# A change to a kernel

A Trainium2 kernel in Tile for eight cores. Each change is traced through the code before it is run; then its result is given, and at the end why.

## The inputs

From the reference program:

~~~python
D_MODEL = 1024
BATCH = 1
SEQ = 2048
DEPTH = 2
CTX_LEN = 256
GRID_W = 64
Q_BLOCK = 128
ROPE_THETA = 10000.0
EPS = 1e-6
MLA_HEADS = 6
MLA_Q_RANK = 256
MLA_KV_RANK = 128
MLA_NOPE = 64
MLA_ROPE = 32
MLA_V = 64
MLA_WIDTH = MLA_HEADS * MLA_V
GQA_HEADS = 6
GQA_KV_HEADS = 2
GQA_HEAD_DIM = 64
GQA_WIDTH = GQA_HEADS * GQA_HEAD_DIM
CONV_CH = 256
CONV_K = 31
MIX_WIDTH = MLA_WIDTH + GQA_WIDTH + CONV_CH
L_MLA_KV = 0
L_MLA_KR = L_MLA_KV + MLA_KV_RANK
L_GQA_K = L_MLA_KR + MLA_ROPE
L_GQA_V = L_GQA_K + GQA_KV_HEADS * GQA_HEAD_DIM
KV_COLS = L_GQA_V + GQA_KV_HEADS * GQA_HEAD_DIM
OFF_MLA_Q = 0
OFF_KV = OFF_MLA_Q + MLA_Q_RANK
OFF_GQA_Q = OFF_KV + KV_COLS
OFF_CONV = OFF_GQA_Q + GQA_WIDTH
OFF_GATE = OFF_CONV + 2 * CONV_CH
IN_COLS = OFF_GATE + MIX_WIDTH
kernel_name = "hybrid_mla_gqa_conformer_dit"
_drawn_inputs = setup_float32
def setup_float32(seed: int = 0) -> dict:
    key = jax.random.key(0)
    ks = jax.random.split(key, 24)
    f32 = jnp.float32
    nrm = lambda k, shape, s: jax.random.normal(k, shape, f32) * s
    L, D = DEPTH, D_MODEL
    return {
        'x': nrm(ks[0], (BATCH, SEQ, D), 1.0),
        'c': nrm(ks[1], (BATCH, D), 1.0),
        'ctx': nrm(ks[2], (BATCH, CTX_LEN, D), 1.0),
        'c_ctx': nrm(ks[3], (D,), 1.0),
        'norm_w': 1.0 + nrm(ks[4], (L, D), 0.05),
        'w_mod': nrm(ks[5], (L, D, 3 * D), 0.5 * D ** -0.5),
        'b_mod': nrm(ks[6], (L, 3 * D), 0.02),
        'w_in': nrm(ks[7], (L, D, IN_COLS), D ** -0.5),
        'mla_q_norm': 1.0 + nrm(ks[8], (L, MLA_Q_RANK), 0.05),
        'mla_w_uq': nrm(ks[9], (L, MLA_Q_RANK, MLA_HEADS * (MLA_NOPE + MLA_ROPE)), MLA_Q_RANK ** -0.5),
        'mla_kv_norm': 1.0 + nrm(ks[10], (L, MLA_KV_RANK), 0.05),
        'mla_w_ukv': nrm(ks[11], (L, MLA_KV_RANK, MLA_HEADS * (MLA_NOPE + MLA_V)), MLA_KV_RANK ** -0.5),
        'gqa_q_norm': 1.0 + nrm(ks[12], (L, GQA_HEAD_DIM), 0.05),
        'gqa_k_norm': 1.0 + nrm(ks[13], (L, GQA_HEAD_DIM), 0.05),
        'conv_dw_w': nrm(ks[14], (L, CONV_K, CONV_CH), CONV_K ** -0.5),
        'conv_dw_b': nrm(ks[15], (L, CONV_CH), 0.02),
        'conv_ln_w': 1.0 + nrm(ks[16], (L, CONV_CH), 0.05),
        'conv_ln_b': nrm(ks[17], (L, CONV_CH), 0.02),
        'conv_pw_w': nrm(ks[18], (L, CONV_CH, CONV_CH), CONV_CH ** -0.5),
        'conv_pw_b': nrm(ks[19], (L, CONV_CH), 0.02),
        'w_out': nrm(ks[20], (L, MIX_WIDTH, D), MIX_WIDTH ** -0.5),
        'final_norm_w': 1.0 + nrm(ks[21], (D,), 0.05),
    }
def setup_float32(seed=0):
    import zlib
    import numpy as np
    out = dict(_drawn_inputs(seed))
    spreads = {}
    factors = {'ctx': 8.0,
     'c_ctx': 7.48,
     'norm_w': 8.0,
     'b_mod': 6.087,
     'mla_q_norm': 8.0,
     'mla_w_uq': 4.122,
     'mla_kv_norm': 8.0,
     'gqa_q_norm': 8.0,
     'gqa_k_norm': 8.0,
     'conv_dw_b': 8.0,
     'conv_ln_w': 8.0,
     'conv_ln_b': 8.0,
     'conv_pw_b': 8.0}
    for name, (base, spread) in spreads.items():
        noise = np.random.default_rng([zlib.crc32(name.encode()), seed]).standard_normal(out[name].shape)
        drawn = base * np.exp(spread * noise) if base else spread * noise
        out[name] = __import__('jax').numpy.asarray(drawn.astype(out[name].dtype))
    for name, factor in factors.items():
        out[name] = (out[name] * factor).astype(out[name].dtype)
    return out
def setup_inputs():
    return {k: jnp.asarray(v).astype(jnp.bfloat16) for k, v in setup_float32(0).items()}
~~~

## The kernel

This version passes the check below. Parts that the changes do not touch are left out, as marked.

~~~python
import numpy as np
import concourse.bass as bass
from concourse import mybir
from concourse.masks import make_identity
from concourse.replica_groups import get_cc_xor_peer_info
F32, F16, BF16 = mybir.dt.float32, mybir.dt.float16, mybir.dt.bfloat16
AF, ALU, AX = mybir.ActivationFunctionType, mybir.AluOpType, mybir.AxisListType
ALL = ("core_a", "core_b", "hbm")
GROUPS = [list(range(8))]
EPS = 1e-6
KONE = 64.0
def input_shard_spec():
# ... lines 13 to 36 left out
TILES = [(0, 128), (128, 128), (256, 32)]
def kernel(tc, ins, outs):
    nc = tc.nc
    out = outs[0]
    V, S, P, T, SY = nc.vector, nc.scalar, nc.gpsimd, nc.tensor, nc.sync
    pid = nc.partition_id()
    from contextlib import ExitStack
    es = ExitStack()
    with es:
        cst = es.enter_context(tc.sbuf_pool(name="cst", bufs=1))
        wp = es.enter_context(tc.sbuf_pool(name="wp", bufs=1))
        st = es.enter_context(tc.sbuf_pool(name="st", bufs=2))
        kp = es.enter_context(tc.sbuf_pool(name="kp", bufs=1))
        dr = es.enter_context(tc.tile_pool(name="dr", bufs=1, space=bass.MemoryType.DRAM))
        pp = es.enter_context(tc.psum_pool(name="pp", bufs=2))
        cnt = [0]
        def ps_mm(dtype=F32, free=512):
            cnt[0] += 1
            return pp.tile([128, free], dtype, name=f"mm{cnt[0]}", tag="mm", bufs=3)
        def ps_st():
            cnt[0] += 1
            return pp.tile([128, 512], F32, name=f"st{cnt[0]}", tag="st", bufs=3)
        def ps_o(dtype=F32, free=512):
            cnt[0] += 1
            return pp.tile([128, free], dtype, name=f"po{cnt[0]}", tag="po", bufs=2)
        SLOT = {}
        for nm in ("xhat", "xb0", "xb1", "xb2", "gb0", "gb1"):
# ... lines 64 to 69 stand in the diff
            SLOT[nm] = ("A", 4608, 5)
        def stage():
            t = stile([128, 2048], F16, "stg")
            return [t[:, q * 768:(q + 1) * 768].rearrange("p (h d) -> p h d", h=6) for q in range(2)]
        SLOT["stg"] = SLOT["diag"] = ("big4", 4096, 3)
        def stile(shape, dtype, tag, bufs=None):
            cnt[0] += 1
            if tag in SLOT:
                slot, size, bufs = SLOT[tag]
                es_ = mybir.dt.size(dtype)
                free = int(np.prod(shape[1:]))
                t = st.tile([128, size // es_], dtype, name=f"{tag}{cnt[0]}", tag=slot, bufs=bufs)
                v = t[0:shape[0], 0:free]
                if len(shape) == 3:
                    v = v.rearrange("p (a b) -> p a b", b=shape[2])
                return v
            return st.tile(shape, dtype, name=f"{tag}{cnt[0]}", tag=tag, bufs=bufs)
        id32 = cst.tile([128, 128], F32, name="id32")
        id16 = cst.tile([128, 128], F16, name="id16")
        idb = cst.tile([128, 128], BF16, name="idb")
        make_identity(nc, id32[:])
        V.tensor_copy(id16[:], id32[:])
        V.tensor_copy(idb[:], id32[:])
        mhalf = cst.tile([128, 16], F32, name="mhalf")
        V.memset(mhalf[:], -0.5)
        vecc = cst.tile([16, 128], BF16, name="vecc")
        S.dma_start(out=vecc[0:8, :], in_=ins["c"][:, :].flatten().rearrange("(r p) -> r p", p=128))
        S.dma_start(out=vecc[8:16, :], in_=ins["c_ctx"][:].rearrange("(r p) -> r p", p=128))
        vec = cst.tile([86, 128], BF16, name="vec")
        row = {}
        at = 0
        for nm, n in (("norm_w", 16), ("b_mod", 48), ("mla_q_norm", 4),
# ... lines 102 to 104 left out
            S.dma_start(out=vec[at:at + n, :], in_=flat.rearrange("(r p) -> r p", p=128))
            row[nm] = at
            at += n
        dww = cst.tile([124, 128], BF16, name="dww")
        S.dma_start(out=dww[:], in_=ins["conv_dw_w"][:, :, :].flatten().rearrange("(r p) -> r p", p=128))
        wmt = wp.tile([128, 8, 1024], BF16, name="wmt", tag="w_out", bufs=1)
        wm = [wmt[:].rearrange("p a b -> p (a b)")[:, l * 3072:(l + 1) * 3072].rearrange("p (k n) -> p k n", k=8) for l in range(2)]
        for l in range(2):
            SY.dma_start(out=wm[l], in_=ins["w_mod"][l, :, :].rearrange("(k p) n -> p k n", p=128))
        x = [cst.tile([n, 1024], F32, name=f"x{i}") for i, (o, n) in enumerate(TILES)]
        xb = [stile([n, 1024], BF16, f"xb{i}", bufs=1) for i, (o, n) in enumerate(TILES)]
        SY.dma_start(out=xb[0][:], in_=ins["x"][0, 0:128, :])
        SY.dma_start(out=xb[1][:], in_=ins["x"][0, 128:256, :])
        SY.dma_start(out=xb[2][:], in_=ins["ctx"][0, :, :])
        WG = ((256, 672), (0, 256), (672, 1056), (1056, 1184, 1312, 1440), (1184, 1312, 1440, 1568),
              (1568, 1952), (1952, 2336), (2336, 2592))
        def load_weights(l, gate=None, first=0):
            src = ins["w_in"][l, :, :].rearrange("(k p) n -> p k n", p=128)
            wmap, wv = {}, []
# ... lines 124 to 130 stand in the diff
                    else:
                        w = wp.tile([128, 8, 416], BF16, name=f"w{l}_{gi}", tag="w_in", bufs=3)
                    at_ = 0
                    if gate is not None and gi >= first:
                        V.tensor_copy(w[:, 0, 0:1], gate)
                    for a, b in zip(g[::2], g[1::2]):
                        SY.dma_start(out=w[:, :, at_:at_ + b - a], in_=src[:, :, a:b])
                        wmap[a, b] = (w, at_ - a)
                        at_ += b - a
# ... lines 140 to 145 left out
            uq = wp.tile([128, 2, 576], BF16, name=f"uq{l}", tag="uq", bufs=1)
            SY.dma_start(out=uq[:], in_=ins["mla_w_uq"][l, :, :].rearrange("(k p) n -> p k n", p=128))
            ukv = wp.tile([128, 768], BF16, name=f"ukv{l}", tag="ukv", bufs=1)
            SY.dma_start(out=ukv[:], in_=ins["mla_w_ukv"][l, :, :])
            load_in((1, 2, 3, 4, 5, 6, 7))
            pw = wp.tile([128, 2, 256], BF16, name=f"pw{l}", tag="pw", bufs=2)
            SY.dma_start(out=pw[:], in_=ins["conv_pw_w"][l, :, :].rearrange("(k p) n -> p k n", p=128))
            return get, uq, ukv, pw
        def load_wout(l):
            wo = wp.tile([128, 8, 1024], BF16, name=f"wo{l}", tag="w_out", bufs=1)
            SY.dma_start(out=wo[:], in_=ins["w_out"][l, :, :].rearrange("(k p) n -> p k n", p=128))
# ... lines 157 to 159 left out
        P.dma_start(out=rope[:], in_=rtab[bass.ds(pid * 3, 3), :, :].rearrange("t p f -> p t f"))
# ... lines 161 to 206 left out
        wts = load_weights(0, modR[:, 0, 0:1], 1)
        MB = cst.tile([128, 24, 2, 2], F32, name="MB")
# ... lines 209 to 212 left out
        G = cst.tile([128, 2, 2, 8], F32, name="G")
# ... lines 214 to 218 left out
        def gate_bcast(l, s):
            gb = stile([128, 1024], F32, f"gb{s}", bufs=1)
            for hh in range(2):
                pg = ps_mm()
                for j in range(4):
                    gc = stile([128, 128], F32, "gcol")
                    V.tensor_copy(gc[:], MB[:, 16 + hh * 4 + j, l, s:s + 1].broadcast_to([128, 128]))
                    T.matmul(pg[:, j * 128:(j + 1) * 128], gc[:], id32[:], start=True, stop=True)
                S.copy(gb[:, hh * 512:(hh + 1) * 512], pg[:])
            return gb
        def rstd_of(ss, n, w, scale):
            ms = stile([128, 8], F32, "ms")
            rs = stile([128, 8], F32, "rs", bufs=6)
            P.tensor_scalar(ms[0:n, 0:w], ss, scale, EPS, op0=ALU.mult, op1=ALU.add)
            P.tensor_tensor(rs[0:n, 0:w], ms[0:n, 0:w], mhalf[0:n, 0:w], op=ALU.pow)
            return rs[0:n, 0:w]
        KB = [kp.tile([128, 8, 288], F16, name=f"kb{i}", tag=f"kb{i}", bufs=1) for i in range(6)]
        KCB = [kp.tile([128, 2, 8, 16], F16, name=f"kcb{i}") for i in range(6)]
        def init_kb():
            for i in (0, 1, 4, 2, 5, 3):
                for t in (KCB[i], KB[i]):
                    V.tensor_copy(t[96:128].rearrange("p a b -> p (a b)")[:, 0:1] if t is KB[i] else t[96:128, 0, 0, 0:1],
                                  modR[96:128, 0, 0:1])
                    P.memset(t[96:128], KONE if i < 4 else 0.0)
        kbn = [0, 0]
        negX = [cst.tile([128, 97], F16, name=f"negX{i}") for i in range(4)]
        for z in negX:
            P.memset(z[:], 0.0)
# ... lines 247 to 284 stand in the diff
                gw = gqw[:, j, l, :]
                for i in range(3):
                    V.scalar_tensor_tensor(tab[:, i, 0, :], rope[:, i, 64:128], f, gw, op0=ALU.mult, op1=ALU.mult)
                    sv = rope[:, i, 128:192].rearrange("p (a h f) -> p a h f", a=2, h=2)
                    gv = gw.rearrange("p (a h f) -> p a h f", a=2, h=2)
                    ov = tab[:, i, 1, :].rearrange("p (a h f) -> p a h f", a=2, h=2)
                    for q in range(2):
                        V.scalar_tensor_tensor(ov[:, :, q, :], sv[:, :, q, :], f, gv[:, :, 1 - q, :],
                                               op0=ALU.mult, op1=ALU.mult)
            def do_rope(src, n, nh, d, ct, stb, tag):
# ... lines 295 to 298 left out
                V.tensor_tensor(Av, src, ctb, op=ALU.mult)
                f = d // 4
                sv = src.rearrange("p h (a q f) -> p h a q f", a=2, q=2)
                bv = B[0:n, 0:nh, 0:d].rearrange("p h (a q f) -> p h a q f", a=2, q=2)
                tv = stb.rearrange("p (a q f) -> p a q f", a=2, q=2)
                for q in range(2):
                    V.tensor_tensor(bv[:, :, :, q, :], sv[:, :, :, 1 - q, :],
                                    tv[:, :, q, :].unsqueeze(1).broadcast_to([n, nh, 2, f]), op=ALU.mult)
                V.tensor_tensor(Av, Av, Bv, op=ALU.add)
                return Av
            def inproj(ps, o, n, a, b, k_parts):
                for k in range(8):
# ... lines 311 to 321 stand in the diff
                c32 = stile([128, 2, 128], F32, "c32")
                chi = stile([128, 2, 128], F16, "chi", bufs=3)
                clo = stile([128, 2, 128], F16, "clo", bufs=3) if hilo else None
                for j in range(nk):
                    gcol = VT[:, grow + j:grow + j + 1]
                    V.tensor_scalar(c32[:, j, 0:n], pt[:, j * n:(j + 1) * n], gcol, gscale, op0=ALU.mult, op1=ALU.mult)
                S.copy(chi[:, 0:nk, 0:n], c32[:, 0:nk, 0:n])
                if hilo:
                    V.tensor_tensor(clo[:, 0:nk, 0:n], c32[:, 0:nk, 0:n], chi[:, 0:nk, 0:n], op=ALU.subtract)
                res.extend([chi, clo][0:parts])
                yield
            def split(dst, src, sl, eng=V):
                S.copy(dst[0][sl], src)
                if hilo:
                    eng.tensor_tensor(dst[1][sl], src, dst[0][sl], op=ALU.subtract)
# ... lines 337 to 348 stand in the diff
                        try:
# ... lines 350 to 356 stand in the diff
            P.memset(VS[:, :, :, 64:65], 1.0)
            P.memset(VCt[:, :, 64:65], 1.0)
            def kv_chain(i):
                o, n = TILES[i]
                ps = ps_mm()
                inproj(ps[0:n, 0:416], o, n, 256, 672, parts)
                kv = stile([128, 416], F32, "kv")
                S.copy(kv[0:n, :], ps[0:n, 0:416])
                yield
                sq = stile([128, 416], F32, "sq")
                ss = stile([128, 8], F32, "kss", bufs=3)
                S.activation(sq[0:n, 0:128], kv[0:n, 0:128], AF.Square, accum_out=ss[0:n, 0:1])
                S.activation(sq[0:n, 160:288], kv[0:n, 160:288], AF.Square)
                V.tensor_reduce(ss[0:n, 1:3], sq[0:n, 160:288].rearrange("p (g d) -> p g d", g=2), axis=AX.X, op=ALU.add)
                V.tensor_scalar(ss[0:n, 1:3], ss[0:n, 1:3], 2.0, None, op0=ALU.mult)
                rs = rstd_of(ss[0:n, 0:3], n, 3, 1.0 / 128)
                yield
                ct = []
                yield from normT(kv[0:n, 0:128], n, 1, rs[:, 0:1], row["mla_kv_norm"] + l, 1.0, ct)
                pks = []
                for g in range(2):
                    pk = ps_mm()
                    for q in range(parts):
                        T.matmul(pk[0:n, 0:384], ct[q][:, 0, 0:n], ukv[:, g * 384:(g + 1) * 384], start=(q == 0), stop=(q == parts - 1))
                    pks.append(pk[0:n, 0:384].rearrange("p (h d) -> p h d", h=3))
                vdst = VS[:, i, :, :] if i < 2 else VCt[:]
                stg = stage()
                for g in range(2):
                    split(stg, pks[g][:, :, 0:64], (slice(0, n), slice(g * 3, g * 3 + 3), slice(0, 64)))
                    S.copy(vdst[:, g * 3:g * 3 + 3, 0:64], pks[g][:, :, 64:128])
                P.tensor_copy(vdst[:, 6:8, 0:64], kv[0:n, 288:416].rearrange("p (g d) -> p g d", g=2))
# ... lines 388 to 394 stand in the diff
                    P.memset(stg[q][0:n, 0:2, 64:96], 0.0)
                gk = stile([128, 2, 64], F32, "gk")
                V.tensor_tensor(gk[0:n], kv[0:n, 160:288].rearrange("p (g d) -> p g d", g=2),
                                rs[:, 1:3].unsqueeze(2).broadcast_to([n, 2, 64]), op=ALU.mult)
# ... lines 399 to 424 stand in the diff
                qb = stile([128, 640], F32, "qb")
                for a, b, w0 in ((0, 256, 0), (256, 640, 416)):
                    ps = ps_st()
                    inproj(ps[0:n, 0:b - a], o, n, a + w0, b + w0, parts)
                    S.copy(qb[0:n, a:b], ps[0:n, 0:b - a])
                yield
                sq = stile([128, 640], F32, "sqq", bufs=1)
                ss = stile([128, 8], F32, "kss", bufs=3)
                S.activation(sq[0:n, 0:256], qb[0:n, 0:256], AF.Square, accum_out=ss[0:n, 0:1])
                S.activation(sq[0:n, 256:640], qb[0:n, 256:640], AF.Square)
                V.tensor_reduce(ss[0:n, 1:7], sq[0:n, 256:640].rearrange("p (g d) -> p g d", g=6), axis=AX.X, op=ALU.add)
                V.tensor_scalar(ss[0:n, 1:7], ss[0:n, 1:7], 4.0, None, op0=ALU.mult)
                rs = rstd_of(ss[0:n, 0:7], n, 7, 1.0 / 256)
                yield
                ct = []
                yield from normT(qb[0:n, 0:256], n, 2, rs[:, 0:1], row["mla_q_norm"] + 2 * l, 96.0 ** -0.5, ct)
                q32 = stile([128, 6, 96], F32, "q32")
                for g in range(2):
                    pq = ps_mm()
                    for k in range(2):
                        for q in range(parts):
                            T.matmul(pq[0:n, 0:288], ct[q][:, k, 0:n], uq[:, k, g * 288:(g + 1) * 288],
                                     start=(k == 0 and q == 0), stop=(k == 1 and q == parts - 1))
                    S.copy(q32[0:n, g * 3:g * 3 + 3, :], pq[0:n, 0:288].rearrange("p (h d) -> p h d", h=3))
                yield
                stg = stage()
                split(stg, q32[0:n, :, 0:64], (slice(0, n), slice(0, 6), slice(0, 64)))
# ... lines 452 to 456 left out
            QB = {}
            def q_gqa(i):
                o, n = TILES[i]
                qb, rs = QB[i]
                stg = stage()
# ... lines 462 to 469 left out
                yield
                heads_T(stg, QS, n, o, 6, 6, (128, 96) if hilo else (96,))
            P.memset(QS[0][96:128, 0:6 if hilo else 12, :], 0.0)
            if hilo:
                P.memset(QS[1][96:128, :, :], 0.0)
            interleave(q_chain(i) for i in range(2 if last else 3))
            ntok = 256 if last else 288
            YC = stile([128, 2, 348], F16, "YC", bufs=1)
            if not last:
                P.memset(YC[:], 0.0)
            HB = stile([128, 2, 4, 15], F16, "HB", bufs=1)
            if last:
                P.memset(HB[:], 0.0)
            def chmajor(ps, a):
                for k in range(8):
                    T.matmul(ps, w(k, a, a + 128), hh[0][:, k, 0:ntok], start=(k == 0), stop=(k == 7))
            for c in range(2):
                pa, pg = ps_st(), ps_st()
                chmajor(pg[:, 0:ntok], 1312 + c * 128)
                chmajor(pa[:, 0:ntok], 1056 + c * 128)
                th = stile([128, 288], F32, "th")
                S.activation(th[:, 0:ntok], pg[:, 0:ntok], AF.Tanh, scale=0.5)
                V.scalar_tensor_tensor(YC[:, c, 15:271], th[:, 0:256], 1.0, pa[:, 0:256], op0=ALU.add, op1=ALU.mult)
                if not last:
                    V.scalar_tensor_tensor(YC[:, c, 301:333], th[:, 256:288], 1.0, pa[:, 256:288], op0=ALU.add, op1=ALU.mult)
            P.tensor_copy(HB[:, :, 0, :], YC[:, :, 15:30])
            P.tensor_copy(HB[:, :, 1, :], YC[:, :, 256:271])
# ... lines 497 to 504 stand in the diff
                chmajor(pg[:, 0:ntok], 1568 + j * 128)
                th = stile([128, 288], F32, "th")
# ... lines 507 to 513 stand in the diff
            wd = 256 if last else 318
            CVs, late = {}, {}
            def halo():
              with tc.issue_after(late[0].ins):
                for c in range(2):
                    V.tensor_copy(YC[:, c, 0:15], HR[:, bass.ds(pid, 1), c * 60 + 15:c * 60 + 30].rearrange("p a t -> p (a t)"))
                    V.tensor_copy(YC[:, c, 271:286], HR[:, bass.ds(pid + 2, 1), c * 60:c * 60 + 15].rearrange("p a t -> p (a t)"))
                    if not last:
                        V.tensor_copy(YC[:, c, 286:301], HR[:, bass.ds(pid, 1), c * 60 + 45:c * 60 + 60].rearrange("p a t -> p (a t)"))
                        V.tensor_copy(YC[:, c, 333:348], HR[:, bass.ds(pid + 2, 1), c * 60 + 30:c * 60 + 45].rearrange("p a t -> p (a t)"))
            def conv_pe(c):
                pc = ps_mm()
                dg = {}
                def diags(u):
                    dg[u] = stile([128, 16, 128], BF16, "diag")
                    with tc.issue_after(late[0].ins):
                        for t in range(u * 16, min(31, u * 16 + 16)):
                            V.tensor_scalar(dg[u][:, t % 16, :], idb[:], DWT[:, l, t, c:c + 1], None, op0=ALU.mult)
                diags(0)
                yield
                diags(1)
                yield
                for t in range(31):
                    T.matmul(pc[:, 0:wd], dg[t // 16][:, t % 16, :], YC[:, c, t:t + wd], start=(t == 0), stop=(t == 30))
                    if t % 5 == 4 and t < 30:
                        yield
# ... lines 540 to 544 left out
            def conv_ln(i):
                    o, n = TILES[i]
                    co = o if i < 2 else 286
                    pt = ps_mm()
# ... lines 549 to 554 left out
                    rs = rstd_of(mv[0:n, 1:2], n, 1, 1.0)
                    z = stile([128, 256], F32, "z")
                    V.tensor_scalar(z[0:n], pt[0:n, 0:256], mv[0:n, 0:1], rs, op0=ALU.subtract, op1=ALU.mult)
                    yield
                    pt2 = ps_mm()
                    for c in range(2):
                        T.transpose(pt2[:, c * 128:c * 128 + n], z[0:n, c * 128:(c + 1) * 128], id32[0:n, 0:n])
                    for c in range(2):
                        zz = stile([128, 128], F32, "zz")
                        lw, lb = row["conv_ln_w"] + 2 * l + c, row["conv_ln_b"] + 2 * l + c
                        V.tensor_scalar(zz[:, 0:n], pt2[:, c * 128:c * 128 + n], VT[:, lw:lw + 1], VT[:, lb:lb + 1],
                                        op0=ALU.mult, op1=ALU.add)
                        th = stile([128, 288], F32, "th")
                        S.activation(th[:, 0:n], zz[:, 0:n], AF.Tanh, scale=0.5)
                        V.scalar_tensor_tensor(cT[:, c, o:o + n], th[:, 0:n], 1.0, zz[:, 0:n], op0=ALU.add, op1=ALU.mult)
            def conv_pw():
                hb = stile([128, 2], F32, "hb")
                V.tensor_scalar(hb[:], VT[:, row["conv_pw_b"] + 2 * l:row["conv_pw_b"] + 2 * l + 2], 0.5, None, op0=ALU.mult)
                for m in range(2):
                    pc = ps_mm()
                    for c in range(2):
                        T.matmul(pc[:, 0:ntok], pw[:, c, m * 128:(m + 1) * 128], cT[:, c, 0:ntok], start=(c == 0), stop=(c == 1))
                    tmp = stile([128, 288], F32, "th")
                    S.activation(tmp[:, 0:ntok], pc[:, 0:ntok], AF.Identity, bias=hb[:, m:m + 1], scale=0.25)
                    V.tensor_tensor(yT[:, 6 + m, 0:ntok], tmp[:, 0:ntok], gT[:, 6 + m, 0:ntok], op=ALU.mult)
            KT, KC = {}, {}
            def load_one(kh, q):
                cnt[0] += 1
# ... lines 583 to 588 stand in the diff
                    pieces = [(0, 64, KD[0]), (64, 128, KD[1])]
                for a, b, kd in pieces:
                    SY.dma_start(out=kt[a:b, :, :], in_=kd[0:b - a, :, cols])
                for a, b, kd in pieces:
# ... lines 593 to 600 stand in the diff
            def load_lo(kh):
                if hilo and 1 not in KT[kh]:
                    load_one(kh, 1)
            O = {}
            def get_o(j, i):
                if (j, i) not in O:
                    O[j, i] = stile([TILES[i][1], 2, 64], F16, f"O{i}")
                return O[j, i]
            def finish(j, i):
                o, n = TILES[i]
                pt = ps_mm(F16, 1024)
                T.transpose(pt[:, 0:n], O[j, i][:].rearrange("p h d -> p (h d)"), id16[0:n, 0:n])
                V.tensor_tensor(yT[:, j, o:o + n], pt[:, 0:n], gT[:, j, o:o + n], op=ALU.mult)
            def kvh(h):
                return h if h < 6 else 6 + (h - 6) // 3
            def neg_dve(mx, n):
# ... lines 617 to 620 left out
                V.tensor_scalar(z[0:n, 96:97], m1[0:n], 1.0 / KONE, None, op0=ALU.mult)
                return z
            def neg_pe(h, z, n, o):
                pr = ps_mm()
                T.matmul(pr[0:97, 0:n], z[0:n, :], id16[0:n, 0:n], start=True, stop=True)
                late[0] = V.tensor_copy(QS[1 if hilo and h >= 6 else 0][96:97, h, o:o + n], pr[96:97, 0:n])
            MX, NZ = {}, {}
            def s_part(h, j):
                kt = KT[kvh(h)][0]
# ... lines 630 to 655 left out
            def kchunk(kh, a_, rows, c):
                kt = KT[kh][a_]
# ... lines 658 to 701 left out
            def do_part(h, j, wait):
                s_part(h, j)
                if j in (4, 9, 10):
                    negw.append([wait, h, {4: 0, 9: 1, 10: 2}[j]])
            def do_negs(force=False):
                for e in negw:
                    e[0] -= 1
                while negw and (force or negw[0][0] < 0):
                    _, h, t = negw.pop(0)
# ... lines 711 to 714 left out
            def slot(h, extra):
# ... lines 716 to 725 left out
                kt = KT[h]
                for g in range(9):
# ... lines 728 to 732 left out
                    if g % 4 == 0:
                        pt = stile([128, 8, 256], BF16, "pt")
# ... lines 735 to 799 left out
                        pts.append(stile([128, 6, 384], BF16, "pt"))
# ... lines 801 to 818 left out
            def out_proj(i, a, ks):
                o, n = TILES[i]
                ps = ps_mm()
                for k in ks:
                    T.matmul(ps[0:n, :], yT[:, k, o:o + n], wo[:, k, a:a + 512], start=(k == ks[0]), stop=(k == ks[-1]))
                tmp = stile([128, 512], F32, "otmp")
                V.tensor_tensor(tmp[0:n], ps[0:n, :], GB[min(i, 2) // 2][0:n, a:a + 512], op=ALU.mult)
                V.tensor_tensor(x[i][:, a:a + 512], x[i][:, a:a + 512], tmp[0:n], op=ALU.add)
            with tc.manual_schedule(engines={mybir.EngineType.PE}):
# ... lines 828 to 832 left out
                tl = range(2 if last else 3)
                nop = lambda: None
                qg = [q_gqa(i) for i in tl]
                for j in range(10 if last else 11):
# ... lines 837 to 839 left out
                for ge in qg:
                    next(ge, None)
                gates(4)
                for t in tl:
                    o, n = TILES[t]
# ... lines 845 to 847 left out
                for ge in qg:
                    next(ge, None)
                cg = [conv_pe(c) for c in range(2)]
                lng = [conv_ln(i) for i in tl]
                lnstep = [nop] + [lambda ge=ge: next(ge, None) for ge in lng]
                EX = {
                    1: [halo] + ([] if last else [next_weights]),
                    2: [lambda: next(cg[0], None)] * 8 + [lambda: list(cg[0])],
                    3: [lambda: next(cg[1], None)] * 8 + [lambda: list(cg[1])],
                    4: lnstep,
                    5: lnstep,
                }
                FULL = (6, 7, 0, 1, 2, 3, 4, 5)
                UX = {
# ... lines 862 to 870 stand in the diff
                    unit(u, list(UX[u]))
                if last:
                    S.activation(mhalf[:, 0:1], id32[:, 0:1], AF.Sqrt)
                pump(0)
# ... lines 875 to 881 stand in the diff
                fw = stile([128, 1024], BF16, "fw")
                P.dma_start(out=fw[:], in_=ins["final_norm_w"][:].partition_broadcast(128))
                obs.append(fw)
            junk = stile([128, 1024], BF16, "junk", bufs=1)
            ss = stile([128, 1], F32, "ss", bufs=3)
            S.activation(junk[:], x[i][:], AF.Square, accum_out=ss[:])
            rst = stile([128, 1], F32, "m1", bufs=4)
            ms = stile([128, 1], F32, "m1", bufs=4)
            V.tensor_scalar(ms[:], ss[:], 1.0 / 1024, EPS, op0=ALU.mult, op1=ALU.add)
            S.activation(ms[:], ms[:], AF.Sqrt)
            V.reciprocal(rst[:], ms[:])
            rs = rst[:]
            ob = stile([128, 1024], BF16, "ob")
            V.scalar_tensor_tensor(ob[:], x[i][:], rs, obs[0][:], op0=ALU.mult, op1=ALU.mult)
            obs.append(ob)
# ... lines 897 to 904 stand in the diff
        fin = [[(a, wp.tile([128, 3, 1024], BF16, name=f"finw{a}", tag="w_in", bufs=3)) for a in (1, 4, 7)],
               [(1, fq)] + [(4 + 2 * i, t[:, 0:2048].rearrange("p (r f) -> p r f", r=2)) for i, t in enumerate(fk)]]
        tiles = [[t[:] for _, t in parts] for parts in fin]
        with tc.collective(replica_groups=GROUPS, shared_outs=tiles[0] + tiles[1], sems=2) as cc_:
            for arm in tc.SwitchCoreId([mybir.EngineType.Pool, mybir.EngineType.SP], n=128):
                r = arm.logical % 8
                if r:
                    peer = get_cc_xor_peer_info(arm.logical, r)
# ... lines 913 to 916 left out
                else:
                    cc_.wait_entry_barrier(synchronizes=tiles[0] + tiles[1])
                    inc = sum(bin(get_cc_xor_peer_info(arm.logical + q, q).peer_dma_mask).count("1") for q in range(1, 8))
                    for i in range(2):
                        SY.dma_start(out=ov[i, :, 0, :], in_=obs[1 + i][:])
                        cc_.wait_inc(cc_.sems[i], inc, acquire=tiles[i])
                        for (a, t), b in zip(fin[i], [e[0] for e in fin[i][1:]] + [8]):
                            SY.dma_start(out=ov[i, :, a:b, :], in_=t[:, 0:b - a, :])
~~~

## The check

Each version is built for the chip and then run in the instruction-level simulator with its race detector on. The run must end, and the outputs must be finite and agree with the reference within bounds. A version can fail by a data race, a semaphore race, a deadlock, NaN or inf, wrong values, a read of memory that it has not written, or a refusal by the build. The simulator fills memory that was never written with NaN and refuses most reads of bytes that still belong to an earlier tile. Tile gives a tile its slot at its first write; tiles of one tag take their slots in the order in which the code first writes them, while other ready work may be reordered; a deadlock over slots is found when the kernel is built. The race detector takes semaphore waits and drains, with what follows from them, as order. Queue order serves between TensorE's matmuls and transposes, except in the row-tile case below; on another engine it does not order a compute instruction's write after an earlier compute instruction's read, whatever the distance. It also counts as data races, when nothing orders them, two engines on one PSUM bank and 32-partition quadrant, reads included; two matmuls from different row tiles of one tiling mode into one bank and quadrant; and two Pool instructions in which different Q7 cores both read or both write the same 16 partitions, the cores being counted from each operand's start partition. A wait on an engine's compute instruction covers its earlier compute instructions. Most reads of SBUF or PSUM bytes last written under another tensor's name are refused, padding included.

## Change 1, to the kernel above

~~~diff
--- before.py
+++ after.py
@@ -64,6 +64,7 @@
             SLOT[nm] = ("big4", 4096, 3)
         for nm in ("kv", "sq", "qb", "sqq", "q32", "ropeA", "ropeB", "gq", "gk", "h32", "otmp", "cx", "c32", "z", "junk", "ccv", "fw", "ob"):
             SLOT[nm] = ("mid", 2560, 8)
+        SLOT["KSa"] = SLOT["KSb"] = ("mid", 2560, 8)
         for nm in ("th", "zz", "scp"):
             SLOT[nm] = ("sm", 1280, 5)
         for nm in ("h0", "h1", "KS0", "KS1", "pt"):
@@ -124,7 +125,7 @@
             def load_in(gs):
                 for gi in gs:
                     g = WG[gi]
-                    if gi in (3, 4):
+                    if gi in (3, 4) and l == 0:
                         if gi == 3:
                             wv.append(cst.tile([128, 2, 8, 256], BF16, name=f"wv{l}", tag="VX"))
                         w = wv[0][:, gi - 3, :, :]
@@ -247,38 +248,51 @@
         nx = [0]
         HR = cst.tile([128, 10, 120], F16, name="HR")
         P.memset(HR[:], 0.0)
-        def layer(l, wts):
-            w, uq, ukv, pw = wts
+        nwts = []
+        def layer(l, wts, nxt=None):
+            w, uq, ukv, pw = wts[0]
             last = l == 1
             hilo = l == 0
             parts = 2 if hilo else 1
             hh = [stile([128, 8, 288], F16, f"h{i}", bufs=1) for i in range(parts)]
-            xhs = []
-            for i, (o, n) in enumerate(TILES):
-                junk = stile([128, 1024], BF16, "junk", bufs=1)
-                ss = stile([128, 1], F32, "ss", bufs=3)
-                S.activation(junk[0:n, :], x[i][:], AF.Square, accum_out=ss[0:n, :])
-                rs = rstd_of(ss[0:n, :], n, 1, 1.0 / 1024)
-                xh = stile([128, 1024], F32, "xhat")
-                V.tensor_scalar(xh[0:n, :], x[i][:], rs, None, op0=ALU.mult)
-                xhs.append(xh)
-            for k in range(8):
-                pt = ps_mm()
-                for i, (o, n) in enumerate(TILES):
-                    T.transpose(pt[:, o:o + n], xhs[i][0:n, k * 128:(k + 1) * 128], id32[0:n, 0:n])
-                for s, o, n in ((0, 0, 256), (1, 256, 32)):
-                    if hilo or k % 2 == 0:
-                        S.activation(hh[0][:, k, o:o + n], pt[:, o:o + n], AF.Identity,
-                                     bias=MB[:, k, l, s:s + 1], scale=G[:, l, s, k:k + 1])
-                    else:
-                        V.tensor_scalar(hh[0][:, k, o:o + n], pt[:, o:o + n], G[:, l, s, k:k + 1],
-                                        MB[:, k, l, s:s + 1], op0=ALU.mult, op1=ALU.add)
-                if hilo:
-                    h32 = stile([128, 288], F32, "h32")
-                    for s, o, n in ((0, 0, 256), (1, 256, 32)):
-                        V.tensor_scalar(h32[:, o:o + n], pt[:, o:o + n], G[:, l, s, k:k + 1],
-                                        MB[:, k, l, s:s + 1], op0=ALU.mult, op1=ALU.add)
-                    (P if k % 4 == 3 else V).tensor_tensor(hh[1][:, k, :], h32[:], hh[0][:, k, :], op=ALU.subtract)
+            def h_phase(tl):
+                segs = [(TILES[i][0], TILES[i][1], i // 2) for i in tl]
+                xhs = []
+                for i in tl:
+                    o, n = TILES[i]
+                    junk = stile([128, 1024], BF16, "junk", bufs=1)
+                    ss = stile([128, 1], F32, "ss", bufs=3)
+                    S.activation(junk[0:n, :], x[i][:], AF.Square, accum_out=ss[0:n, :])
+                    rs = rstd_of(ss[0:n, :], n, 1, 1.0 / 1024)
+                    xh = stile([128, 1024], F32, "xhat")
+                    V.tensor_scalar(xh[0:n, :], x[i][:], rs, None, op0=ALU.mult)
+                    xhs.append(xh)
+                yield
+                if tl == (0, 1, 2):
+                    segs = [(0, 256, 0), (256, 32, 1)]
+                for k in range(8):
+                    pt = ps_mm()
+                    for xh, i in zip(xhs, tl):
+                        o, n = TILES[i]
+                        T.transpose(pt[:, o:o + n], xh[0:n, k * 128:(k + 1) * 128], id32[0:n, 0:n])
+                    for o, n, sx in segs:
+                        if hilo or k % 2 == 0:
+                            S.activation(hh[0][:, k, o:o + n], pt[:, o:o + n], AF.Identity,
+                                         bias=MB[:, k, l, sx:sx + 1], scale=G[:, l, sx, k:k + 1])
+                        else:
+                            V.tensor_scalar(hh[0][:, k, o:o + n], pt[:, o:o + n], G[:, l, sx, k:k + 1],
+                                            MB[:, k, l, sx:sx + 1], op0=ALU.mult, op1=ALU.add)
+                    if hilo:
+                        h32 = stile([128, 288], F32, "h32")
+                        for o, n, sx in segs:
+                            V.tensor_scalar(h32[:, o:o + n], pt[:, o:o + n], G[:, l, sx, k:k + 1],
+                                            MB[:, k, l, sx:sx + 1], op0=ALU.mult, op1=ALU.add)
+                        (P if k % 4 == 3 else V).tensor_tensor(hh[1][:, k, :], h32[:], hh[0][:, k, :], op=ALU.subtract)
+                    if k % 2:
+                        yield
+            if not last:
+                for _ in h_phase((0, 1, 2)):
+                    pass
             Cq = stile([128, 3, 2, 64], F32, "Cq", bufs=1)
             Ck = stile([128, 3, 2, 64], F32, "Ck", bufs=1)
             for tab, j, f in ((Cq, 0, 0.125), (Ck, 1, 1.0)):
@@ -311,11 +325,14 @@
                     for q in range(k_parts):
                         T.matmul(ps, hh[q][:, k, o:o + n], w(k, a, b), start=(k == 0 and q == 0),
                                  stop=(k == 7 and q == k_parts - 1))
+            early = [False]
+            def ps_x(dtype=F32, free=512):
+                return ps_mm(dtype, free) if early[0] else ps_o(dtype, free)
             def normT(src, n, nk, rs, grow, gscale, res):
                 xh = stile([128, 256], F32, "cx")
                 V.tensor_scalar(xh[0:n, 0:nk * 128], src, rs, None, op0=ALU.mult)
                 yield
-                pt = ps_o()
+                pt = ps_x()
                 for j in range(nk):
                     T.transpose(pt[:, j * n:(j + 1) * n], xh[0:n, j * 128:(j + 1) * 128], id32[0:n, 0:n])
                 yield
@@ -337,12 +354,12 @@
             def heads_T(stg, dst, n, o, h0, nh, rows):
                 for q in range(parts):
                     r = rows[q]
-                    pt = ps_o(F16, 1024)
+                    pt = ps_x(F16, 1024)
                     for h in range(nh):
                         T.transpose(pt[0:r, h * n:(h + 1) * n], stg[q][0:n, h, 0:r], id16[0:n, 0:n])
                     (S.copy if q == 0 or (nh == 6 and h0 == 0) else V.tensor_copy)(dst[q][0:r, h0:h0 + nh, o:o + n],
                                                           pt[0:r, 0:nh * n].rearrange("p (h n) -> p h n", h=nh))
-            def interleave(gens):
+            def weave(gens):
                 gens = list(gens)
                 while gens:
                     for g in list(gens):
@@ -350,7 +367,18 @@
                             next(g)
                         except StopIteration:
                             gens.remove(g)
-            KS = [stile([96, 8, 288], F16, f"KS{i}", bufs=1) for i in range(parts)]
+                    yield
+            def interleave(gens):
+                for _ in weave(gens):
+                    pass
+            if last:
+                KS = [stile([96, 8, 160], F16, "KSa"), stile([96, 8, 128], F16, "KSb")]
+            else:
+                KS = [stile([96, 8, 288], F16, f"KS{i}", bufs=1) for i in range(parts)]
+            def ks_at(i):
+                if not last:
+                    return KS, TILES[i][0]
+                return ([KS[1]], 0) if i == 1 else ([KS[0]], 64 * i)
             VS = stile([128, 2, 8, 65], F16, "VS", bufs=1)
             VCt = stile([32, 8, 65], F16, "VCt", bufs=1)
             VCS = stile([16, 2, 8, 65], F16, "VCS", bufs=1)
@@ -388,7 +416,7 @@
                 kr = do_rope(kv[0:n, 128:160].unsqueeze(1), n, 1, 32, rope[0:n, i, 0:32], rope[0:n, i, 32:64], "kr")
                 split(stg, kr.broadcast_to([n, 6, 32]), (slice(0, n), slice(0, 6), slice(64, 96)))
                 yield
-                heads_T(stg, KS, n, o, 0, 6, (96, 96))
+                heads_T(stg, ks_at(i)[0], n, ks_at(i)[1], 0, 6, (96, 96))
                 yield
                 stg = stage()
                 for q in range(parts):
@@ -399,26 +427,43 @@
                 gr = do_rope(gk[0:n], n, 2, 64, Ck[0:n, i, 0, :], Ck[0:n, i, 1, :], "gk")
                 split(stg, gr, (slice(0, n), slice(0, 2), slice(0, 64)))
                 yield
-                heads_T(stg, KS, n, o, 6, 2, (96, 96))
-            interleave(kv_chain(i) for i in range(3))
-            if l == 0:
-                init_kb()
-            SY.dma_start(out=VCS[:, 0, :, :], in_=VCt[0:16])
-            SY.dma_start(out=VCS[:, 1, :, :], in_=VCt[16:32])
-            KD = [dr.tile([96, 8, 8 * 288], F16, name=f"KD{l}_{q}") for q in range(parts)]
-            VX = cst.tile([128, 8, 1040], F16, name=f"VX{l}", tag="VX")
-            VC = cst.tile([128, 1040], F16, name=f"VC{l}", tag="VC")
-            sends = [(KD[q][:, :, :], KS[q][:].rearrange("p h t -> p (h t)"), "R p f -> S p R f") for q in range(parts)]
-            sends += [(VX[:], VS[:].rearrange("p a h d -> p (a h d)"), "R p f -> S p R f"),
-                      (VC[:], VCS[:].rearrange("p a h d -> p (a h d)"), "R p f -> S (R p) f"),
-                      ]
+                heads_T(stg, ks_at(i)[0], n, ks_at(i)[1], 6, 2, (96, 96))
+            if last:
+                KD = [dr.tile([96, 8, 8 * 160], F16, name="KDa"), dr.tile([96, 8, 8 * 128], F16, name="KDb")]
+            else:
+                KD = [dr.tile([96, 8, 8 * 288], F16, name=f"KD{l}_{q}") for q in range(parts)]
+            ksend = [(d[:, :, :], k[:].rearrange("p h t -> p (h t)"), "R p f -> S p R f") for d, k in zip(KD, KS)]
             def send(part):
                 with tc.collective(replica_groups=GROUPS, shared_outs=[d for d, _, _ in part], sems=len(part)) as cc_:
                     incs = [cc_.remote_dma_broadcast_einops(d, a, remote_sem=sm, repeat=pat)
                             for (d, a, pat), sm in zip(part, cc_.sems)]
                     for (d, a, pat), sm, inc in zip(part, cc_.sems, incs):
                         cc_.wait_inc(sm, inc, acquire=[d])
-            send(sends[0:1])
+            if last:
+                early[0] = True
+                yield
+                yield from h_phase((0, 2))
+                yield from weave(kv_chain(i) for i in (0, 2))
+                send(ksend[0:1])
+                yield True
+                early[0] = False
+                for _ in h_phase((1,)):
+                    pass
+                interleave([kv_chain(1)])
+            else:
+                interleave(kv_chain(i) for i in range(3))
+                init_kb()
+            SY.dma_start(out=VCS[:, 0, :, :], in_=VCt[0:16])
+            SY.dma_start(out=VCS[:, 1, :, :], in_=VCt[16:32])
+            VX = cst.tile([128, 8, 1040], F16, name=f"VX{l}", tag="VX")
+            VC = cst.tile([128, 1040], F16, name=f"VC{l}", tag="VC")
+            vsend = [(VX[:], VS[:].rearrange("p a h d -> p (a h d)"), "R p f -> S p R f"),
+                     (VC[:], VCS[:].rearrange("p a h d -> p (a h d)"), "R p f -> S (R p) f")]
+            if last:
+                send(ksend[1:])
+                send(vsend)
+            else:
+                send(ksend[0:1])
             QS = [stile([128, 12, 288], F16, f"QS{i}", bufs=1) for i in range(parts)]
             def q_chain(i):
                 o, n = TILES[i]
@@ -497,8 +542,8 @@
             if not last:
                 P.tensor_copy(HB[:, :, 2, :], YC[:, :, 301:316])
                 P.tensor_copy(HB[:, :, 3, :], YC[:, :, 318:333])
-            sends.append((HR[:, 1:9, :], HB[:].rearrange("p c s t -> p (c s t)"), "R p f -> S p R f"))
-            send(sends[1:])
+            hsend = [(HR[:, 1:9, :], HB[:].rearrange("p c s t -> p (c s t)"), "R p f -> S p R f")]
+            send(hsend if last else ksend[1:] + vsend + hsend)
             gT = stile([128, 8, 288], F16, "gT", bufs=1)
             def gates(j):
                 pg = ps_st()
@@ -507,7 +552,6 @@
                 S.activation(th[:, 0:ntok], pg[:, 0:ntok], AF.Tanh, scale=0.5)
                 V.scalar_tensor_tensor(gT[:, j, 0:ntok], th[:, 0:ntok], 1.0, pg[:, 0:ntok], op0=ALU.add, op1=ALU.mult)
             wo = load_wout(l)
-            nwts = []
             def next_weights():
                 with tc.issue_after(late[0].ins):
                     nwts.append(load_weights(1, HR[:, 1, 0:1]))
@@ -583,6 +627,16 @@
                 bi = kbn[0] % 4 if q == 0 else 4 + kbn[1] % 2
                 kt, kc = KB[bi], KCB[bi]
                 kbn[q] += 1
+                KT.setdefault(kh, {})[q] = kt
+                KC[kh, q] = kc
+                if last:
+                    a, b = kh * 160, kh * 128
+                    SY.dma_start(out=kt[0:96, :, 0:128], in_=KD[0][:, :, a:a + 128])
+                    SY.dma_start(out=kt[0:96, :, 256:288], in_=KD[0][:, :, a + 128:a + 160])
+                    for u in range(2):
+                        SY.dma_start(out=kc[0:96, u, :, :], in_=KD[0][:, :, a + 128 + u * 16:a + 144 + u * 16])
+                    SY.dma_start(out=kt[0:96, :, 128:256], in_=KD[1][:, :, b:b + 128])
+                    return
                 cols = slice(kh * 288, (kh + 1) * 288)
                 pieces = [(0, 96, KD[q])]
                 if hilo and kh >= 6 and q == 1:
@@ -593,8 +647,6 @@
                     for u in range(2):
                         SY.dma_start(out=kc[a:b, u, :, :],
                                      in_=kd[0:b - a, :, kh * 288 + 256 + u * 16:kh * 288 + 272 + u * 16])
-                KC[kh, q] = kc
-                KT.setdefault(kh, {})[q] = kt
             def load_hi(kh):
                 if kh not in KT:
                     load_one(kh, 0)
@@ -862,9 +914,19 @@
                     0: [nop, conv_pw],
                     1: [nop] * 8 + [lambda: GB.__setitem__(0, gate_bcast(l, 0))] + [nop] * 4
                        + ([] if last else [lambda: GB.__setitem__(1, gate_bcast(l, 1))]),
-                    2: [nop] * 11 + [f for i in tl if i != 1 for a in (0, 512) for f in (lambda i=i, a=a: out_proj(i, a, FULL), nop)],
-                    3: ([final_half] if last else []) + [nop] * 12 + [lambda a=a: out_proj(1, a, FULL[:6]) for a in (0, 512)],
+                    2: [nop] * 11 + [lambda i=i, a=a: out_proj(i, a, FULL) for i in tl if i != 1 for a in (0, 512)],
+                    3: [final_half] if last else [],
                 }
+                done = []
+                def step():
+                    if not done and next(nxt):
+                        done.append(1)
+                if not last:
+                    UX[2] += [step] * 3
+                    UX[3] = [step] * 12
+                UX[3] += [nop] * (12 - len(UX[3])) + [lambda a=a: out_proj(1, a, FULL[:6]) for a in (0, 512)]
+                if not last:
+                    UX[3] += [step] * 4
                 for h in range(6):
                     slot(h, list(EX.get(h, [])))
                 for u in range(4):
@@ -875,7 +937,6 @@
                 do_pend()
             for a in (0, 512):
                 out_proj(1, a, (4, 5))
-            return nwts[0] if nwts else None
         obs = []
         def final(i):
             if not i:
@@ -897,8 +958,11 @@
         ov = out[0, :, :].rearrange("(r i p) f -> i p r f", r=8, i=2)
         def final_half():
             final(0)
-        nw = layer(0, wts)
-        layer(1, nw)
+        second = layer(1, nwts)
+        for _ in layer(0, [wts], second):
+            pass
+        for _ in second:
+            pass
         final(1)
         fq = st.tile([128, 3, 1024], BF16, name="finq", tag="QS1", bufs=1)
         fk = [kp.tile([128, 2304], BF16, name=f"fink{i}", tag=f"kb{i}", bufs=1) for i in (4, 5)]
~~~

### Trace

1. Hunks in order.
 - `SLOT["KSa"] = SLOT["KSb"]`: tag "mid", 2560 B, 8 slots.
 - `load_in`: groups 3 and 4 of layer 1 leave tag "VX" for "w_in" (3 slots).
 - `layer` becomes a generator. `h_phase(tl)` replaces the h block; it touches xhat (big4, 3 slots), h0 (A, 5 slots) and PSUM "mm".
 - `ps_x`: "mm" while `early[0]`, else "po".
 - `weave`, `ks_at`, and a split KS for layer 1.
 - KDa (160 tokens per head) and KDb (128) in DRAM, with the sends regrouped.
 - HR is sent alone in layer 1.
 - `nwts` becomes global.
 - `load_one` has a layer-1 branch.
 - UX lists call `step`.
 - The driver creates `second` and runs layer 0 with it.

2. Generator control. `second = layer(1, nwts)` runs nothing yet. Its body begins at the first `next(nxt)`, in UX[2]. `wts[0]` is then read; `nwts` was filled by `next_weights` in EX[1], earlier. Layer 0 itself reaches no `yield`, because those at layer level stand under `if last`. The `done` list stops calls after `yield True`, so StopIteration cannot escape. If the steps run out, or `unit` drops some, `for _ in second` finishes the rest. No yield lies inside a printed `with` of layer 1's early part. Closed.

3. Counting steps. Trip 1 ends at the bare `yield`. Trip 2 does squares and xhat. Trips 3 to 6 do k = 0..7 in pairs. The weave follows with about nine rounds (some kv_chain lines are printed only in part), then the True. 3+12+4 = 19 calls are offered. Either count is harmless by step 2.

4. Are x[0] and x[2] final at trip 2? UX[2] is eleven nops, then `out_proj(i, a, FULL)` for (0,0), (0,512), (2,0), (2,512), then three steps. Both halves of both tiles are emitted before the first step, so Tile sees the read of x after the writes. x[1] is completed by `out_proj(1, a, (4, 5))` after the schedule block, and `h_phase((1,))` runs after `yield True`, hence after layer 0 ends. If True were not reached by then, the order would still hold.

5. Did closing up the nops move an out_proj ahead of its yT? The first, (0,0), keeps index 11. Those for tile 2 move from 15 and 17 to 13 and 14. Writers of yT rows 0 to 5 for tile 2 come through `finish`, whose callers are in lines left out. Tile 1's stay at 12 and 13 in layer 0, and in layer 1 move from 13 and 14 to 12 and 13. The layer-0 index 12 already suffices with the same attention structure, so layer 1's shift closes. Tile 2's shift cannot be closed from printed lines; no printed line shows its yT late.

6. big4 slots (3): GB[0] and GB[1] hold two. Trip 2 needs two xhats at once, since `xhs` is held through all eight k. Does it deadlock? GB[1] is read only by `out_proj(2, ...)`, emitted before the steps, so it is released. GB[0]+xhat+xhat = 3 of 3. The chains' `stg` tiles come after the k = 7 transposes release both xhats, leaving two slots. Chain 0 and chain 2 hold one stg each; each is consumed by `heads_T` before that chain's second `stage()`. Fits exactly.

7. mid slots (8): KSa takes 8·160·2 = 2560 B, the exact slot size; KSb takes 2048 B. Live in the early part: KSa, kv(0), kv(2), leaving five. One chain's gk, ropeA and ropeB take three; the second chain can start and wait on the first's releases, which come from earlier work. Before KSa is written, kv, sq, cx and c32 follow the same pattern. Closed.

8. A slots: layer 1's h0 is first written on trip 3, at the end of unit 2, and stays held. Unit 3's pts (`[128, 6, 384]`, 4608 B) have four slots. 2304 keys in 128-row chunks make 18 chunks, about three pts a unit if a tile holds six chunks. Could the fixed PE order require a fifth? Only if weighted sums lag scores by more than about one unit; the unit body is left out. Three fit in four. A residual risk, not a shown fault.

9. PSUM: "po" stays with the attention, since `ps_x` gives "mm" under `early`. Each chain step emits its evacuation next to, or one round after, its matmuls. At worst pt(0) and pt(2) are live together, then pk0 and pk1 of one chain: at most three of three, each freed by ACT or VectorE work depending on earlier PE work only. Does `pkB0` wait for `pkA0`? Yes, and `pkA0`'s readers are emitted before it. F16 × 1024 is 2048 B, one bank. The segments `(0,128,0)` and `(256,32,1)` read exactly the columns transposed; columns 128 to 255 are not read.

10. w_in slots: layer 1 now cycles eight groups through three slots: 0, 1, 2, then 3 after a release, and so on. Each has a `V.tensor_copy(w[:, 0, 0:1], gate)` reading HR[:, 1, 0:1]. Is there a cycle with the later HR write? Group 3 waits for group 0 (kv_chain(1)); 4 and 5 wait for 1 and 2 (q_chain); 6 and 7 wait for 3 and 4 (conv `chmajor`). The conv matmuls need no HR. `send(hsend)` must follow the gate reads of 6 and 7, which follow the conv matmuls. Gates use 5, 6 and 7 afterwards. The chain is acyclic. Width: groups 3 and 4 need 256 of 416 columns.

11. VX tag: without a layer-1 wv tile the sequence is wv0, VX0, VX1. VX1 is written by `send(vsend)` after layer 0's units. Local readers of VX0 precede it in code; the collective covers shared outs on the peers, as it did for the same tile before.

12. Early writes over layer-0 single-buffer tiles: Cq and Ck (last read in q_gqa and kv_chain), VS and VCt (last read by the V send and the VCS DMA). All those readers are emitted before unit 2, so the slots can pass. YC, HB, QS and gT of layer 1 come after layer 0. uq and ukv of layer 1 were loaded in EX[1]; pw has two buffers.

13. Layout. `ks_at(0)` gives offset 0, `ks_at(2)` gives 64·2 = 128 in KSa, so 0..127 and 128..159 are filled; `ks_at(1)` fills KSb 0..127. All eight heads and 96 rows are written, columns 64 to 95 of the GQA stg coming from the memset. Receiver, head 0: KDa 0:128 → kt 0:128, 128:160 → kt 256:288, KDb 0:128 → kt 128:256; kc u=0 takes 128:144, u=1 takes 144:160. Head 3: a = 480, b = 384. Head 7: a = 1120, ending at 1280 = 8·160; b = 896, ending at 1024. All in bounds and same dtype. Row 96 and up of kt stays from `init_kb`, still called once in layer 0.

14. Collectives. Layer 0's groups equal the old ones: KD0, then KD1, VX, VC, HR. Layer 1's are KDa, KDb, VX+VC, HR, each with its own sems and `wait_inc(..., acquire=[d])`. Every core emits the same order. KDa is a fresh DRAM tile, so its early arrival overwrites nothing. The Trainium skill warns about remote writes beside DMA transposes; none is printed.

15. Weighing. No printed line gives a fault. The open points are the A slots in unit 3 (step 8) and tile 2's earlier out_proj (step 5). The riskiest new access is xhat in big4 while GB is held, closed by `out_proj(2, ...)` standing before the first `step`. Forecast: the version should pass; a slot deadlock is the likeliest alternative.

Verdict before the run: it passes the check (chance of passing: 72 in 100).

### Result

The version passed the check.

## Why change 1 passed

A near version deadlocked:

~~~text
concourse.bass_interp.DeadlockException: Deadlock detected!
Tile QS0975_4265 (needed by I-4266, InstMemset from kernel.py::517) is waiting for a slot of tag 'QS0' of pool 'st' (bufs=1); all of that tag's slots are held by QS0123_770.
Tile wo1_4453 (needed by I-4454, InstDMACopy from kernel.py::157) is waiting for a slot of tag 'w_out' of pool 'wp' (bufs=1); all of that tag's slots are held by wo0_1133.
Tile gcol1472_6079 (needed by I-6080, InstTensorCopy from kernel.py::226) is waiting for a slot of tag 'gcol' of pool 'st' (bufs=2); all of that tag's slots are held by gcol1470_6073, gcol1471_6076.
[cut]
~~~

From that version to this one:

~~~diff
--- before.py
+++ after.py
@@ -446,5 +446,5 @@
                 yield from weave(kv_chain(i) for i in (0, 2))
                 send(ksend[0:1])
-                yield
+                yield True
                 early[0] = False
                 for _ in h_phase((1,)):
@@ -918,5 +918,8 @@
                     3: [final_half] if last else [],
                 }
-                step = lambda: next(nxt, None)
+                done = []
+                def step():
+                    if not done and next(nxt):
+                        done.append(1)
                 if not last:
                     UX[2] += [step] * 3
~~~

The fragile place is where layer 1's generator must stop. Layer 0 calls `step` 3 + 12 + 4 = 19 times, if `unit` runs every entry. Layer 1 hands control back once at its bare `yield`, five times in `h_phase((0, 2))` and nine times in the weave: eight yields per `kv_chain`, plus the round in which the chains end. `yield True` is therefore the sixteenth return, and three calls remain.

With `next(nxt, None)` the seventeenth call resumes after the send. No layer-level yield follows, so the rest of layer 1 is emitted inside layer 0's last unit, before layer 0's tail.

The message fits. `wo1` waits for `w_out` (bufs=1), held by `wo0`. `out_proj(1, a, (4, 5))` of layer 0 still has to read `wo0`, and that call now stands after all of layer 1 in code order. QS0975 waits on QS0123 and `gcol` on its two predecessors; these are likely parts of the same jam, though the readers of QS are not all printed.

In the passing version the sixteenth call receives True, `done` is filled, and later calls do nothing. `for _ in second` resumes layer 1 only after layer 0 has written its last read. The deciding rule is in the code and message: a single slot passes only when its holder's readers can finish, and first writes of tiles of one tag follow code order.

On a chip. No chip run of this version is shown, and a pass in the simulator leaves that open.

The trace in hindsight. The forecast was right. Step 2 decided it: "The `done` list stops calls after `yield True`", with `for _ in second` finishing later. Step 3 is false in "some kv_chain lines are printed only in part": all its yields are printed, eight with normT's three, so the weave returns exactly nine times, and True is call 16 of 19. Step 15 ranked the xhat slots as riskiest, while the near version broke at the stop.

Step 5 (tile 2's earlier `out_proj`) and step 8 (A slots in unit 3) rested on left-out lines; the pass settles both. Step 9's "Yes" to `pkB0` waiting for `pkA0` does not follow: "mm" has three slots, so `pkA0`, `pkA1` and `pkB0` can be live together, and `pkB1` is the first that has to wait for one of them; the conclusion of that step is not changed. No second fault was named.

To carry over. When a generator's later work is pulled into an earlier layer by a fixed number of calls, count its yields against the calls and find what stops the spare calls from emitting past the point where single-slot tiles of the earlier layer still have readers to come.
